# Expert-block index bookkeeping: the gather index, scatter index and combine weight get separate buffers, and the waits around them are rearranged

A Trainium2 kernel in raw Bass, reviewed for correctness before it was run.

## The reference

~~~python
import jax, jax.numpy as jnp
from jax import lax
import numpy as np
D_MODEL = 1024
BATCH = 1
SEQ = 512
DEPTH = 1
CHUNK = 64
MIX_WIDTH = D_MODEL
GM_WIDTH = MIX_WIDTH // 2
GM_BLOCK = 128
GM_GROUPS = 4
GM_CH = GM_WIDTH // GM_GROUPS
MLA_HEADS = 8
QK_NOPE = 64
QK_ROPE = 32
QK_DIM = QK_NOPE + QK_ROPE
V_DIM = 64
MLA_WIDTH = MLA_HEADS * V_DIM
Q_LORA = 384
KV_LORA = 256
ROPE_THETA = 10000.0
Q_BLOCK = 128
IN_COLS = 2 * GM_WIDTH + Q_LORA + KV_LORA + QK_ROPE
N_EXPERTS = 64
TOP_K = 8
N_GROUPS = 8
TOPK_GROUPS = 4
EXPERT_FF = 256
SHARED_FF = 256
ROUTED_SCALE = 2.5
EXPERT_BLOCK = 8
EPS = 1e-6
kernel_name = "hybrid_gmlp_mla_moe_adaln_trunk"
def rms_norm(x, g):
    xf = x.astype(jnp.float32)
    y = xf * lax.rsqrt(jnp.mean(xf * xf, axis=-1, keepdims=True) + EPS)
    return (y * g.astype(jnp.float32)).astype(x.dtype)
def layer_norm(x, g, b):
    xf = x.astype(jnp.float32)
    mu = jnp.mean(xf, axis=-1, keepdims=True)
    xc = xf - mu
    y = xc * lax.rsqrt(jnp.mean(xc * xc, axis=-1, keepdims=True) + EPS)
    return (y * g.astype(jnp.float32) + b.astype(jnp.float32)).astype(x.dtype)
def rope_tables(positions):
    inv_freq = 1.0 / (ROPE_THETA ** (jnp.arange(0, QK_ROPE, 2, dtype=jnp.float32) / QK_ROPE))
    ang = positions.astype(jnp.float32)[..., None] * inv_freq
    return jnp.cos(ang)[:, :, None, :], jnp.sin(ang)[:, :, None, :]
def apply_rope(x, cos, sin):
    xf = x.astype(jnp.float32)
    x1, x2 = jnp.split(xf, 2, axis=-1)
    return jnp.concatenate([x1 * cos - x2 * sin, x1 * sin + x2 * cos], axis=-1).astype(x.dtype)
def gmlp_mixer(uv, ln_g, ln_b, w_s, b_s):
    B, S, _ = uv.shape
    uv = jax.nn.gelu(uv, approximate=False)
    u, v = jnp.split(uv, 2, axis=-1)
    v = v.reshape(B, S // GM_BLOCK, GM_BLOCK, GM_GROUPS, GM_CH)
    v = layer_norm(v, ln_g, ln_b)
    mask = jnp.tril(jnp.ones((GM_BLOCK, GM_BLOCK), dtype=w_s.dtype))
    ws = w_s * mask
    gate = jnp.einsum('gts,bnsgc->bntgc', ws, v) + b_s.T[:, :, None]
    return u * gate.reshape(B, S, GM_WIDTH)
def chunk_causal_attention(q, k, v):
    B, S, H, Dq = q.shape
    nb = S // Q_BLOCK
    scale = QK_DIM ** -0.5
    k_chunk = jnp.arange(S) // CHUNK
    qb = jnp.moveaxis(q.reshape(B, nb, Q_BLOCK, H, Dq), 1, 0)
    def block(args):
        q_blk, i = args
        q_chunk = (i * Q_BLOCK + jnp.arange(Q_BLOCK)) // CHUNK
        s = jnp.einsum('bqhd,bkhd->bhqk', q_blk, k).astype(jnp.float32) * scale
        allowed = k_chunk[None, :] <= q_chunk[:, None]
        s = jnp.where(allowed, s, -jnp.inf)
        p = jax.nn.softmax(s, axis=-1).astype(v.dtype)
        return jnp.einsum('bhqk,bkhd->bqhd', p, v)
    out = lax.map(block, (qb, jnp.arange(nb)))
    return jnp.moveaxis(out, 0, 1).reshape(B, S, H, v.shape[-1])
def mla_mixer(q_lat, kv_lat, k_pe, cos, sin, q_a_g, w_q_up, kv_a_g, w_kv_up, q_norm_g, k_norm_g):
    B, S, _ = q_lat.shape
    q = (rms_norm(q_lat, q_a_g) @ w_q_up).reshape(B, S, MLA_HEADS, QK_DIM)
    kv = (rms_norm(kv_lat, kv_a_g) @ w_kv_up).reshape(B, S, MLA_HEADS, QK_NOPE + V_DIM)
    k_nope, v = kv[..., :QK_NOPE], kv[..., QK_NOPE:]
    k_pe_h = jnp.broadcast_to(k_pe[:, :, None, :], (B, S, MLA_HEADS, QK_ROPE))
    k = jnp.concatenate([k_nope, k_pe_h], axis=-1)
    q = rms_norm(q, q_norm_g)
    k = rms_norm(k, k_norm_g)
    q = jnp.concatenate([q[..., :QK_NOPE], apply_rope(q[..., QK_NOPE:], cos, sin)], axis=-1)
    k = jnp.concatenate([k[..., :QK_NOPE], apply_rope(k[..., QK_NOPE:], cos, sin)], axis=-1)
    out = chunk_causal_attention(q, k, v)
    return out.reshape(B, S, MLA_WIDTH)
def moe_ffn(h, w_router, router_bias, w_gate, w_up, w_down, ws_gate, ws_up, ws_down):
    B, S, D = h.shape
    t = h.reshape(-1, D)
    n_tok = t.shape[0]
    scores = jax.nn.sigmoid((t @ w_router).astype(jnp.float32))
    biased = scores + router_bias.astype(jnp.float32)
    grp = biased.reshape(n_tok, N_GROUPS, N_EXPERTS // N_GROUPS)
    grp_score = jnp.sum(lax.top_k(grp, 2)[0], axis=-1)
    _, gidx = lax.top_k(grp_score, TOPK_GROUPS)
    gmask = jnp.sum(jax.nn.one_hot(gidx, N_GROUPS, dtype=jnp.float32), axis=-2)
    emask = jnp.repeat(gmask, N_EXPERTS // N_GROUPS, axis=-1) > 0
    _, eidx = lax.top_k(jnp.where(emask, biased, -jnp.inf), TOP_K)
    w = jnp.take_along_axis(scores, eidx, axis=-1)
    w = w / jnp.sum(w, axis=-1, keepdims=True) * ROUTED_SCALE
    combine = jnp.sum(jax.nn.one_hot(eidx, N_EXPERTS, dtype=jnp.float32) * w[..., None], axis=1)
    combine = combine.astype(t.dtype)
    routed = jnp.zeros_like(t)
    for e0 in range(0, N_EXPERTS, EXPERT_BLOCK):
        sl = slice(e0, e0 + EXPERT_BLOCK)
        hg = jnp.einsum('nd,edf->nef', t, w_gate[sl])
        hu = jnp.einsum('nd,edf->nef', t, w_up[sl])
        hw = jax.nn.silu(hg) * hu * combine[:, sl, None]
        routed = routed + jnp.einsum('nef,efd->nd', hw, w_down[sl])
    shared = (jax.nn.silu(t @ ws_gate) * (t @ ws_up)) @ ws_down
    return (routed + shared).reshape(B, S, D)
def setup_inputs(seed: int = 0) -> dict:
    key = jax.random.key(seed)
    ks = jax.random.split(key, 32)
    L, D = DEPTH, D_MODEL
    def nrm(k, shape, scale):
        return jax.random.normal(k, shape, dtype=jnp.float32) * scale
    def gain(k, shape):
        return 1.0 + 0.02 * jax.random.normal(k, shape, dtype=jnp.float32)
    offset = jax.random.randint(ks[2], (BATCH, 1), 0, 256, dtype=jnp.int32) * CHUNK
    positions = offset + jnp.arange(SEQ, dtype=jnp.int32)[None, :]
    return {
        "x": nrm(ks[0], (BATCH, SEQ, D), 1.0),
        "c": nrm(ks[1], (BATCH, D), 1.0),
        "positions": positions,
        "norm_mix_g": gain(ks[3], (L, D)),
        "norm_ffn_g": gain(ks[4], (L, D)),
        "w_ada": nrm(ks[5], (L, D, 6 * D), 0.5 * D ** -0.5),
        "b_ada": nrm(ks[6], (L, 6 * D), 0.02),
        "w_in": nrm(ks[7], (L, D, IN_COLS), D ** -0.5),
        "gm_ln_g": gain(ks[8], (L, GM_GROUPS, GM_CH)),
        "gm_ln_b": nrm(ks[9], (L, GM_GROUPS, GM_CH), 0.02),
        "gm_ws": nrm(ks[10], (L, GM_GROUPS, GM_BLOCK, GM_BLOCK), GM_BLOCK ** -0.5),
        "gm_bs": gain(ks[11], (L, GM_GROUPS, GM_BLOCK)),
        "q_a_g": gain(ks[12], (L, Q_LORA)),
        "w_q_up": nrm(ks[13], (L, Q_LORA, MLA_HEADS * QK_DIM), Q_LORA ** -0.5),
        "kv_a_g": gain(ks[14], (L, KV_LORA)),
        "w_kv_up": nrm(ks[15], (L, KV_LORA, MLA_HEADS * (QK_NOPE + V_DIM)), KV_LORA ** -0.5),
        "q_norm_g": gain(ks[16], (L, QK_DIM)),
        "k_norm_g": gain(ks[17], (L, QK_DIM)),
        "out_norm_g": gain(ks[18], (L, MIX_WIDTH)),
        "w_out": nrm(ks[19], (L, MIX_WIDTH, D), MIX_WIDTH ** -0.5),
        "w_router": nrm(ks[20], (L, D, N_EXPERTS), D ** -0.5),
        "router_bias": nrm(ks[21], (L, N_EXPERTS), 0.01),
        "w_exp_gate": nrm(ks[22], (L, N_EXPERTS, D, EXPERT_FF), D ** -0.5),
        "w_exp_up": nrm(ks[23], (L, N_EXPERTS, D, EXPERT_FF), D ** -0.5),
        "w_exp_down": nrm(ks[24], (L, N_EXPERTS, EXPERT_FF, D), EXPERT_FF ** -0.5),
        "w_sh_gate": nrm(ks[25], (L, D, SHARED_FF), D ** -0.5),
        "w_sh_up": nrm(ks[26], (L, D, SHARED_FF), D ** -0.5),
        "w_sh_down": nrm(ks[27], (L, SHARED_FF, D), SHARED_FF ** -0.5),
    }
def reference(x, c, positions, norm_mix_g, norm_ffn_g, w_ada, b_ada, w_in,
              gm_ln_g, gm_ln_b, gm_ws, gm_bs, q_a_g, w_q_up, kv_a_g, w_kv_up,
              q_norm_g, k_norm_g, out_norm_g, w_out, w_router, router_bias,
              w_exp_gate, w_exp_up, w_exp_down, w_sh_gate, w_sh_up, w_sh_down):
    cos, sin = rope_tables(positions)
    c_act = jax.nn.silu(c)
    o1 = 2 * GM_WIDTH
    o2 = o1 + Q_LORA
    o3 = o2 + KV_LORA
    for l in range(DEPTH):
        mod = c_act @ w_ada[l] + b_ada[l]
        sh1, sc1, g1, sh2, sc2, g2 = [m[:, None, :] for m in jnp.split(mod, 6, axis=-1)]
        h = rms_norm(x, norm_mix_g[l]) * (1.0 + sc1) + sh1
        proj = h @ w_in[l]
        gm_out = gmlp_mixer(proj[..., :o1], gm_ln_g[l], gm_ln_b[l], gm_ws[l], gm_bs[l])
        mla_out = mla_mixer(proj[..., o1:o2], proj[..., o2:o3], proj[..., o3:], cos, sin,
                            q_a_g[l], w_q_up[l], kv_a_g[l], w_kv_up[l], q_norm_g[l], k_norm_g[l])
        mixed = jnp.concatenate([rms_norm(gm_out, out_norm_g[l, :GM_WIDTH]),
                                 rms_norm(mla_out, out_norm_g[l, GM_WIDTH:])], axis=-1)
        x = x + g1 * (mixed @ w_out[l])
        h = rms_norm(x, norm_ffn_g[l]) * (1.0 + sc2) + sh2
        x = x + g2 * moe_ffn(h, w_router[l], router_bias[l], w_exp_gate[l], w_exp_up[l],
                             w_exp_down[l], w_sh_gate[l], w_sh_up[l], w_sh_down[l])
    return x
_drawn_inputs = setup_inputs
def setup_inputs(seed=0):
    import zlib
    import numpy as np
    out = dict(_drawn_inputs(seed))
    spreads = {}
    factors = {'norm_mix_g': 4.232,
     'gm_ln_g': 27.906,
     'gm_ln_b': 32.392,
     'gm_bs': 23.117,
     'q_a_g': 8.0,
     'kv_a_g': 4.703,
     'q_norm_g': 5.923,
     'k_norm_g': 8.0,
     'out_norm_g': 3.948,
     'norm_ffn_g': 2.926}
    for name, (base, spread) in spreads.items():
        noise = np.random.default_rng([zlib.crc32(name.encode()), seed]).standard_normal(out[name].shape)
        drawn = base * np.exp(spread * noise) if base else spread * noise
        out[name] = __import__('jax').numpy.asarray(drawn.astype(out[name].dtype))
    for name, factor in factors.items():
        out[name] = (out[name] * factor).astype(out[name].dtype)
    return out
~~~

## The kernel before

This version passed the check below.

Parts that the change does not touch are left out, as marked.

~~~python
from contextlib import ExitStack
import numpy as np
import concourse.bass as bass
from concourse import mybir
F32 = mybir.dt.float32
F32R = mybir.dt.float32r
I32 = mybir.dt.int32
ALU = mybir.AluOpType
ACT = mybir.ActivationFunctionType
AX = mybir.AxisListType
P = 128
KB = 1024
BIG = 8192.0
NEG = -1.0e30
EPS = 1e-6
CHUNK = 64
TOP_K = 8
N_GROUPS = 8
TOPK_GROUPS = 4
ROUTED_SCALE = 2.5
ROPE_THETA = 10000.0
TWO_PI = (6.28125, 0.00193500518798828125, float(2 * np.pi - 6.28125 - 0.00193500518798828125))
PI_BELOW = 3.1415925
MAGIC = 1.5 * 2.0 ** 23
def trunk_kernel(nc, a, out):
    S, D = a["x"].shape[1:]
    T = S // P
    C = D // P
    GW = a["gm_ln_g"].shape[1] * a["gm_ln_g"].shape[2]
    GG, GB = a["gm_ws"].shape[1:3]
    QL, KL = a["q_a_g"].shape[1], a["kv_a_g"].shape[1]
    QC, KC = QL // P, KL // P
    QD = a["q_norm_g"].shape[1]
    H = a["w_q_up"].shape[2] // QD
    KVD = a["w_kv_up"].shape[2] // H
    VD = (D - GW) // H
    NOPE = KVD - VD
    ROPE = QD - NOPE
    RH = ROPE // 2
    IN = a["w_in"].shape[2]
    LAT = IN - 2 * GW
    NE, _, FF = a["w_exp_gate"].shape[1:]
    FC = FF // P
    EG = NE // N_GROUPS
    BANK = 512
    ADA = a["w_ada"].shape[2] // BANK
    ADA_PE = 4
    MAXX = 32
    NSMALL = 9
    scale = float(QD) ** -0.5
    inv_freq = (1.0 / (np.float32(ROPE_THETA) ** (np.arange(0, ROPE, 2, dtype=np.float32) / np.float32(ROPE)))).astype(np.float32)
    h2_dram = nc.dram_tensor("h2_rows", [S, D], F32).ap()
    y_dram = nc.dram_tensor("expert_sums", [S + P, D], F32).ap()
    with ExitStack() as ctx:
        SLAB = 207 * KB
        ctx.enter_context(nc.sbuf_tensor("slab", [P, SLAB // 4], F32))
# ... lines 57 to 59 left out
        def sem(name):
            return ctx.enter_context(nc.semaphore(name))
        bank = [ctx.enter_context(nc.psum_tensor(f"bank{i}", [P, BANK], F32)) for i in range(8)]
# ... lines 63 to 84 left out
        NPB = 3
# ... lines 86 to 95 left out
        gffn = at("gffn", 159, [P, D])
        ws_g = at("ws_g", 159, [P, C, FF])
        ws_u = at("ws_u", 167, [P, C, FF])
        ws_d = at("ws_d", 175, [P, FC, D])
        sco = at("sco", 151, [P, T, NE])
# ... lines 101 to 119 left out
        HC = C // 2
        w_gu = [[at(f"w_gu{half}_{i}", 40 + 16 * half + 8 * i, [P, 2, HC, FF]) for i in range(2)] for half in range(2)]
        w_d = [at(f"w_d{i}", 72 + 8 * i, [P, FC, D]) for i in range(2)]
        gu_high = [at(f"gu_high{half}", kb, [P, 2, HC, FF], F32R) for half, kb in enumerate((16, 88))]
        gu_low = [at(f"gu_low{half}", kb, [P, 2, HC, FF], F32R) for half, kb in enumerate((24, 102))]
        d_high = at("d_high", 112, [P, FC, D], F32R)
        d_low = at("d_low", 120, [P, FC, D], F32R)
        oute = [at(f"oute{i}", 159 + 4 * i, [P, D]) for i in range(2)]
        pay = at("pay", 96, [P, T, NE, 2])
        selm = at("selm", 100, [P, T, NE])
        posm = at("posm", 101, [P, T, NE])
        onehot = [at(f"onehot{i}", 134 + 2 * i, [P, T, P]) for i in range(2)]
        sgate = [at(f"sgate{i}", 138 + i, [P, FF]) for i in range(2)]
        hw = [at(f"hw{i}", 140 + i, [P, FF]) for i in range(2)]
        hwT = at("hwT", 142, [P, FC, P])
        hwT_high = at("hwT_high", 175, [P, FC, P], F32R)
        hwT_low = at("hwT_low", 176, [P, FC, P], F32R)
        xe = [at(f"xe{i}", 143 + 4 * i, [P, D]) for i in range(2)]
        xeT_high = [at(f"xeT_high{i}", 151 + 16 * i, [P, C, P], F32R) for i in range(2)]
        xeT_low = [at(f"xeT_low{i}", 155 + 16 * i, [P, C, P], F32R) for i in range(2)]
# ... lines 140 to 152 left out
        part = small("part", [P, 1])
        spare = small("spare", [P, 1])
        epsc = small("epsc", [P, 1])
        freq = small("freq", [P, RH])
        cT = small("cT", [P, C])
        cact = small("cact", [P, C])
        b_ada = small("b_ada_rows", [P, BANK])
        acc = [small(f"ada_acc{i}", [P, BANK]) for i in range(2)]
        ss = small("ss", [P, T])
        lnst = small("lnst", [P, T * GG, 6])
        lnmv = small("lnmv", [P, T * GG, 2])
        latss = small("latss", [P, T, 2])
        qkss = small("qkss", [P, 2, T, H])
        oss = small("oss", [P, T, 2])
        ln_g = small("ln_g", [P, GW])
        ln_b = small("ln_b", [P, GW])
        ws_raw = small("ws_raw", [P, GG, GB])
        lsq = at("lsq", place[0], [P, QL])
        ws_low = small("ws_low", [P, GG, GB])
        bsT = small("bsT", [P, GG])
        qa_g = small("qa_g", [P, QC])
        kva_g = small("kva_g", [P, KC])
        qn_g = small("qn_g", [P, QD])
        kn_g = small("kn_g", [P, QD])
        on_g = small("on_g", [P, C])
        rbias = small("rbias", [P, NE])
        posi = small("posi", [P, T], I32)
        posf = small("posf", [P, T])
        ang = small("ang", [P, T, RH])
        turns = small("turns", [P, T, RH])
        cos = small("cos", [P, T, RH])
        sin = small("sin", [P, T, RH])
        den = small("den", [P, T, H])
        nmax = small("nmax", [P, T, H])
        src_i = [small(f"src_i{i}", [P, 2], I32) for i in range(4)]
        combw = [small(f"combw{i}", [P, 1]) for i in range(4)]
        list_i = small("list_i", [P, 2 * MAXX], I32)
        list_f = small("list_f", [P, 2 * MAXX])
        nextra = small("nextra", [P, 1], I32)
        cnt = small("cnt", [P, NE])
        posx = small("posx", [P, T])
        ld = {n: sem("ld_" + n) for n in ("x", "c", "bada", "pos", "gmix", "gffn", "small", "ws", "win", "wq", "wout", "wr", "wsh")}
        ld_ada = [sem("ld_ada0"), sem("ld_ada1")]
        (consts, dve_step, act_step, pool_step, silu_c, cbc_ok, ada_pe, ada_dve, acc_ok, ada_mm, mod_ok, g1_ok,
         g2_ok, ss_ok, std_ok, h_ok, hT_tr, hT_ok, wsT_tr, wsT_ok, proj_mm, proj_ok) = (sem(n) for n in (
            "consts", "dve_step", "act_step", "pool_step", "silu_c", "cbc_ok", "ada_pe", "ada_dve", "acc_ok", "ada_mm",
            "mod_ok", "g1_ok", "g2_ok", "ss_ok", "std_ok", "h_ok", "hT_tr", "hT_ok", "wsT_tr", "wsT_ok", "proj_mm", "proj_ok"))
        (stats_ok, lstd_ok, lrstd_ok, latn_ok, latT_tr, latT_ok, v_ok, gate_mm, gate_ok, kpe_ok, up_mm, up_ok, sq_ok,
         ssq_ok, qstd_ok, ang_ok, trig_ok, qk_ok, qkT_tr, qkT_ok) = (sem(n) for n in (
            "stats_ok", "lstd_ok", "lrstd_ok", "latn_ok", "latT_tr", "latT_ok", "v_ok", "gate_mm", "gate_ok", "kpe_ok",
            "up_mm", "up_ok", "sq_ok", "ssq_ok", "qstd_ok", "ang_ok", "trig_ok", "qk_ok", "qkT_tr", "qkT_ok"))
        (s_mm, nmax_ok, exp_ok, pT_tr, pT_ok, av_mm, o_ok, oss_ok, ostd_ok, orstd_ok, mix_ok, mixT_tr, mixT_ok, out_mm,
         x1_ok, ss2_ok, std2_ok, h2_ok, st_h2, h2T_tr, h2T_ok, rt_mm, sco_ok, selm_ok, pos_mm, pay_ok, lmat_ok, list_mm,
         list_ok) = (sem(n) for n in (
            "s_mm", "nmax_ok", "exp_ok", "pT_tr", "pT_ok", "av_mm", "o_ok", "oss_ok", "ostd_ok", "orstd_ok", "mix_ok",
            "mixT_tr", "mixT_ok", "out_mm", "x1_ok", "ss2_ok", "std2_ok", "h2_ok", "st_h2", "h2T_tr", "h2T_ok", "rt_mm",
            "sco_ok", "selm_ok", "pos_mm", "pay_ok", "lmat_ok", "list_mm", "list_ok"))
        (sgu_mm, ssilu_ok, shw_ok, shT_tr, shT_ok, sd_mm, sh_ok) = (sem(n) for n in (
            "sgu_mm", "ssilu_ok", "shw_ok", "shT_tr", "shT_ok", "sd_mm", "sh_ok"))
        ld_gu = [[sem(f"ld_gu{half}_{i}") for i in range(2)] for half in range(2)]
        ld_d = [sem("ld_d0"), sem("ld_d1")]
        ld_xe = [sem("ld_xe0"), sem("ld_xe1")]
        gu_high_ok = [sem("gu_high0_ok"), sem("gu_high1_ok")]
        gu_low_ok = [sem("gu_low0_ok"), sem("gu_low1_ok")]
        (d_high_ok, d_low_ok, xe_high_ok, xe_low_ok, hwT_high_ok, hwT_low_ok, gu_mm0, st_y, st_zero) = (sem(n) for n in (
            "d_high_ok", "d_low_ok", "xe_high_ok", "xe_low_ok", "hwT_high_ok", "hwT_low_ok", "gu_mm0", "st_y", "st_zero"))
        ld_y = [sem(f"ld_y{i}") for i in range(T)]
        (oh_ok, idx_mm, idx_ok, xe_set, xeT_tr, gu_mm, silu_ok, hw_ok, hwT_tr, d_mm, oute_a,
         oute_v, fin_ok, st_out, posx_ok) = (sem(n) for n in (
            "oh_ok", "idx_mm", "idx_ok", "xe_set", "xeT_tr", "gu_mm", "silu_ok", "hw_ok", "hwT_tr", "d_mm", "oute_a",
            "oute_v", "fin_ok", "st_out", "posx_ok"))
        def num(E, d=0):
# ... lines 225 to 231 left out
        def exists(E):
            return E[0] is not None or E[1] < NE
        def wait(eng, s, value):
            if not isinstance(value, int) or value > 0:
                eng.wait_ge(s, value)
# ... lines 237 to 239 left out
        HEAD = 4
# ... lines 241 to 257 left out
        w_ada_v = a["w_ada"][0].rearrange("(p c) n -> p c n", c=C)
        def bcast(ap, n):
            return ap.rearrange("l n -> (l n)").unsqueeze(0).to_broadcast([P, n])
        cuts = [(n0, min(n0 + BANK, IN)) for n0 in range(0, IN, BANK)]
        NB = len(cuts)
        NI = T * H
        EXTRA0 = NE // 2
        HW = HC // 2
        block = ctx.enter_context(nc.Block())
        @block.sync
        def _(sp):
# ... lines 269 to 294 left out
            def load_gate_up(e, i, half):
                for m, w in enumerate(("w_exp_gate", "w_exp_up")):
                    src = a[w][0, bass.ds(e, 1)].rearrange("o (p c) n -> p (o c) n", c=C)[:, half * HC:(half + 1) * HC, :]
                    sp.dma_start(w_gu[half][i][:, m], src).then_inc(ld_gu[half][i], 16)
            def load_down(e, i):
                sp.dma_start(w_d[i][:], a["w_exp_down"][0, bass.ds(e, 1)].rearrange("o (p c) n -> p (o c) n", c=FC)).then_inc(ld_d[i], 16)
            def down_step(E):
                wait(sp, d_low_ok, num(E, -1))
                apart(sp, "sp")
                load_down(num(E), E[1] % 2)
            def step(E):
                for half in range(2):
                    wait(sp, gu_low_ok[half], num(E, -1))
                    apart(sp, "sp")
                    load_gate_up(num(E), E[1] % 2, half)
                if not (E[0] is None and E[1] == 0):
                    down_step(after(E, -1))
                if E[0] is None and E[1] == 1:
                    for t in range(T):
                        sp.wait_ge(h2_ok, t + 1)
                        sp.dma_start(h2_dram[t * P:(t + 1) * P, :], h2[:, t]).then_inc(st_h2, 16)
            sp.wait_ge(xe_set, 2)
            for t in range(T + 1):
                sp.dma_start(y_dram[t * P:(t + 1) * P, :], xe[0][:]).then_inc(st_zero, 16)
            sp.wait_ge(out_mm, 2 * T)
            every_expert(sp, step)
            down_step((None, NE - 1))
            def extra(i):
                e = sp.value_load(list_i[0:1, bass.ds(i, 1)], min_val=0, max_val=NE - 1)
                sp.wait_ge(d_mm, i + NE)
                apart(sp, "sp")
# ... lines 326 to 329 left out
            sp.wait_ge(d_low_ok, n + NE)
            sp.wait_ge(st_y, n * 16 + 16 * NE)
            apart(sp, "sp")
            for t in range(T):
                sp.dma_start(yrows[t][:], y_dram[t * P:(t + 1) * P, :]).then_inc(ld_y[t], 16)
            for t in range(T):
                sp.wait_ge(fin_ok, t + 1)
# ... lines 337 to 339 left out
        def _(pool):
            pool.memset(ones[:], 1.0).then_inc(consts, 1)
            pool.memset(epsc[:], EPS).then_inc(consts, 1)
            pool.wait_ge(consts, 2)
            pool.affine_select(out=ident[:], in_=ones[:], compare_op=ALU.is_equal, fill=0.0, base=0, pattern=[[-1, P]], channel_multiplier=1).then_inc(consts, 1)
            pool.iota(tok[:], pattern=[[P, T]], base=0, channel_multiplier=1, allow_small_or_imprecise_dtypes=True).then_inc(consts, 1)
            for i in range(RH):
                last = pool.memset(freq[:, i:i + 1], float(inv_freq[i]))
            last.then_inc(consts, 1)
            pool.affine_select(out=tri[:], in_=ones[:], compare_op=ALU.is_gt, fill=0.0, base=0, pattern=[[1, P]], channel_multiplier=-1).then_inc(consts, 1)
            pool.affine_select(out=gtri[:], in_=ones[:, 0:N_GROUPS ** 2].rearrange("p (a b) -> p a b", a=N_GROUPS), compare_op=ALU.is_gt, fill=0.0, base=0,
                               pattern=[[1, N_GROUPS], [-1, N_GROUPS]], channel_multiplier=0).then_inc(consts, 1)
            pool.iota(iota[:], pattern=[[1, P]], base=0, channel_multiplier=0, allow_small_or_imprecise_dtypes=True).then_inc(consts, 1)
            pool.iota(part[:], pattern=[[0, 1]], base=0, channel_multiplier=1, allow_small_or_imprecise_dtypes=True).then_inc(consts, 1)
            pool.iota(spare[:], pattern=[[0, 1]], base=S, channel_multiplier=1, allow_small_or_imprecise_dtypes=True).then_inc(consts, 1)
            pool.wait_ge(ld["ws"], 16)
            pool.affine_select(out=ws_low[:], in_=ws_raw[:], compare_op=ALU.is_ge, fill=0.0, base=0, pattern=[[0, GG], [-1, GB]], channel_multiplier=1).then_inc(consts, 1)
            for t in range(T):
                pool.wait_ge(proj_ok, (t + 1) * NB)
                if t == 0:
                    pool.wait_ge(proj_mm, T * NB)
                pool.tensor_copy(k[:, t, :, NOPE:QD], lat[:, t, QL + KL:LAT].unsqueeze(1).to_broadcast([P, H, ROPE])).then_inc(kpe_ok, 1)
            pool.wait_ge(mixT_tr, C)
            for i in range(2):
                pool.memset(xe[i][:], 0.0).then_inc(xe_set, 1)
            pool.wait_ge(selm_ok, 1)
            pool.iota(eblk[:, 0], pattern=[[0, 3], [1, NE]], base=0, channel_multiplier=0, allow_small_or_imprecise_dtypes=True)
            pool.iota(eblk[:, 1], pattern=[[P, 3], [0, NE]], base=P, channel_multiplier=0, allow_small_or_imprecise_dtypes=True).then_inc(pool_step, 1)
            pool.wait_ge(st_h2, 16 * T)
            last_row = pool.to_reg(S - 1)
            last_result = pool.to_reg(S + P - 1)
            def gather(j, i):
                apart(pool, "pool")
                pool.indirect_dma_start(xe[i][:], None, h2_dram, bass.IndirectOffsetOnAxis(ap=src_i[j][:, 0:1], axis=0),
                                        bounds_check=last_row, oob_is_err=False).then_inc(ld_xe[i], 16)
            def scatter(j, i):
                apart(pool, "pool")
                pool.indirect_dma_start(y_dram, bass.IndirectOffsetOnAxis(ap=src_i[j][:, 1:2], axis=0), oute[i][:], None,
                                        bounds_check=last_result, oob_is_err=False, compute_op=ALU.add).then_inc(st_y, 16)
            pool.wait_ge(xe_set, 2)
            pool.wait_ge(st_zero, 16 * (T + 1))
            for r in range(3):
                pool.wait_ge(idx_ok, r + 1)
                if r == 2:
                    pool.wait_ge(xeT_tr, 1)
                gather(r % 4, r % 2)
            def step(E):
                G = after(E, 3)
                if exists(G):
                    pool.wait_ge(idx_ok, num(G, 1))
                    pool.wait_ge(xeT_tr, num(G, -1))
                    gather(G[1] % 4, G[1] % 2)
                pool.wait_ge(oute_a, num(E, 1))
                pool.wait_ge(oute_v, num(E, 1))
                wait(pool, st_y, times(num(E), 16))
                scatter(E[1] % 4, E[1] % 2)
            every_expert(pool, step)
            def extra(i):
                pool.wait_ge(idx_ok, i + (NE + 1))
                gather(0, 0)
                pool.wait_ge(oute_a, i + (NE + 1))
                pool.wait_ge(oute_v, i + (NE + 1))
                pool.wait_ge(st_y, i * 16 + 16 * NE)
                scatter(0, 0)
            extra_blocks(pool, extra)
        @block.tensor
        def _(pe):
            def bias_row(j):
                pe.matmul(bank[j % 2][:], ident[0:ADA, j:j + 1].to_broadcast([ADA, P]), b_ada[0:ADA, :], start=False, stop=True).then_inc(ada_mm, 1)
            pe.wait_ge(consts, 3)
            pe.wait_ge(cbc_ok, 1)
            pe.wait_ge(ld["bada"], 16)
            for j in range(ADA_PE):
                pe.wait_ge(ld_ada[j % 2], 16 * (j // 2 + 1))
                if j >= 2:
                    pe.wait_ge(mod_ok, j - 1)
                for c in range(C):
                    last = pe.matmul(bank[j % 2][:], cbc[:, c, :], ada_w[j % 2][:, c, :], start=(c == 0), stop=False)
                last.then_inc(ada_pe, 1)
                bias_row(j)
            pe.wait_ge(consts, 11)
            for g in range(GG):
                last = pe.transpose(bank[2][:, g * GB:(g + 1) * GB], ws_low[:, g, :], ident[:])
            last.then_inc(wsT_tr, 1)
            for t in range(T):
                pe.wait_ge(h_ok, t + 1)
                for half in range(2):
                    i = 2 * t + half
                    if i >= 4:
                        pe.wait_ge(hT_ok, i - 3)
                    for c4 in range(4):
                        last = pe.transpose(bank[4 + i % 4][:, c4 * P:(c4 + 1) * P], h[:, t, half * 4 + c4::C], ident[:])
                    last.then_inc(hT_tr, 1)
            pe.wait_ge(ld["win"], 16)
            pe.wait_ge(hT_ok, 2 * T)
# ... lines 435 to 465 left out
            HQ, HK = H // 2 * QD, H // 2 * KVD
# ... lines 467 to 549 left out
            def shared_gu(t):
                if t >= 2:
                    pe.wait_ge(shw_ok, t - 1)
                for m, w in enumerate((ws_g, ws_u)):
                    for c in range(C):
                        last = pe.matmul(bank[t % 2][:, m * FF:(m + 1) * FF], h2T[:, c, t * P:(t + 1) * P], w[:, c, :], start=(c == 0), stop=(c == C - 1))
                last.then_inc(sgu_mm, 1)
            def shared_hT(t):
                pe.wait_ge(shw_ok, t + 1)
                for j in range(FC):
                    last = pe.transpose(bank[7][:, j * P:(j + 1) * P], hw[t % 2][:, j::FC], ident[:])
                last.then_inc(shT_tr, 1)
            def shared_down(t):
# ... lines 563 to 581 left out
            def indices(i, e, n):
                pe.wait_ge(oh_ok, n + 1)
                wait(pe, idx_ok, n)
                for t in range(T):
                    last = pe.matmul(bank[6][:, 0:2], onehot[i][:, t, :], pay[:, t, bass.ds(e, 1), :].rearrange("p o c -> p (o c)"), start=(t == 0), stop=(t == T - 1))
                last.then_inc(idx_mm, 1)
            def rows_T(i, loads, n):
                pe.wait_ge(ld_xe[i], loads)
                wait(pe, xe_high_ok, times(n, 2))
                wait(pe, xe_low_ok, times(n, 2))
                for c in range(C):
                    last = pe.transpose(bank[c // 4][:, c % 4 * P:(c % 4 + 1) * P], xe[i][:, c::C], ident[:])
                last.then_inc(xeT_tr, 1)
            def three_passes(dst, xh, xl, wh, wl, start, stop):
# ... lines 596 to 598 left out
            def gate_up(i, n, before):
                pe.wait_ge(xe_low_ok, times(n, 2) + 2)
                wait(pe, hw_ok, before)
                for half in range(2):
                    pe.wait_ge(gu_low_ok[half], n + 1)
# ... lines 604 to 607 left out
            def hidden_T(i, n):
                pe.wait_ge(hw_ok, n + 1)
                wait(pe, hwT_low_ok, n)
                for j in range(FC):
                    last = pe.transpose(bank[7][:, j * P:(j + 1) * P], hw[i][:, j::FC], ident[:])
                last.then_inc(hwT_tr, 1)
            def down(n):
                pe.wait_ge(d_low_ok, n + 1)
                pe.wait_ge(hwT_low_ok, n + 1)
                wait(pe, oute_a, n)
                wait(pe, oute_v, n)
                for m in range(2):
                    cols = slice(m * BANK, (m + 1) * BANK)
# ... lines 621 to 623 left out
            def rows_T_of(E):
                rows_T(E[1] % 2, times(pairs(E), 16), num(E))
            def gate_up_of(E):
                gate_up(E[1] % 2, num(E), num(E, -1))
# ... lines 628 to 631 left out
            pe.wait_ge(lmat_ok, 1)
            pe.wait_ge(idx_ok, 3)
            pe.matmul(bank[6][:, 0:2 * MAXX], ones[0:MAXX, :], lmat[0:MAXX], start=True, stop=True).then_inc(list_mm, 1)
            for t in range(T):
# ... lines 636 to 655 left out
            def extra(i):
                e = pe.value_load(list_i[0:1, bass.ds(i, 1)], min_val=0, max_val=NE - 1)
                n = i + NE
                indices(0, e, n)
# ... lines 660 to 665 left out
        def _(act):
# ... lines 667 to 732 left out
            HH = H // 2
# ... lines 734 to 798 left out
            def shared_silu(t):
                act.wait_ge(sgu_mm, t + 1)
                if t >= 2:
                    act.wait_ge(shw_ok, t - 1)
                act.activation(sgate[t % 2][:], bank[t % 2][:, 0:FF], ACT.Silu).then_inc(ssilu_ok, 1)
            def shared_hT_copy(t):
                act.wait_ge(shT_tr, t + 1)
# ... lines 806 to 814 left out
            def gate_up_high(half, i, loads, n):
                act.wait_ge(ld_gu[half][i], loads)
                wait(act, (gu_mm0, gu_mm)[half], n)
                for m in range(2):
                    act.copy(gu_high[half][:, m], w_gu[half][i][:, m]).then_inc(gu_high_ok[half], 1)
            def down_high(i, loads, n):
                act.wait_ge(ld_d[i], loads)
                wait(act, d_mm, n)
                for m in range(2):
                    act.copy(d_high[:, m], w_d[i][:, m]).then_inc(d_high_ok, 1)
# ... lines 825 to 828 left out
            def silu(i, n, free):
                act.wait_ge(gu_mm, n + 1)
                wait(act, hw_ok, free)
                act.activation(sgate[i][:], bank[2 + i][:, 0:FF], ACT.Silu).then_inc(silu_ok, 1)
            def hidden_high(n):
                act.wait_ge(hwT_tr, n + 1)
                wait(act, d_mm, n)
                act.copy(hwT_high[:], bank[7][:, 0:FC * P].rearrange("p (j n) -> p j n", j=FC)).then_inc(hwT_high_ok, 1)
            def out_copy(i, n, stores):
                act.wait_ge(d_mm, n + 1)
                wait(act, st_y, stores)
                act.copy(oute[i][:, 0:BANK], bank[4][:]).then_inc(oute_a, 1)
            def gate_up_high_of(half, E):
                gate_up_high(half, E[1] % 2, times(pairs(E), 32), num(E))
            def down_high_of(E):
                down_high(E[1] % 2, times(pairs(E), 16), num(E))
            def rows_high_of(E):
                if not (E[0] is None and E[1] < 2):
# ... lines 847 to 860 left out
            def step(E):
# ... lines 862 to 868 left out
                if exists(E2):
                    gate_up_high_of(1, E2)
                out_copy(E[1] % 2, num(E), times(num(E, -1), 16))
                if exists(E1):
                    down_high_of(E1)
            every_expert(act, step)
            def extra(i):
# ... lines 876 to 881 left out
                hidden_high(n)
                out_copy(0, n, i * 16 + 16 * NE)
            extra_blocks(act, extra)
        @block.vector
        def _(dve):
# ... lines 887 to 899 left out
            for piece in TWO_PI:
                link(dve.scalar_tensor_tensor(ang[:], turns[:], -piece, ang[:], ALU.mult, ALU.add))
            link(dve.tensor_scalar(ang[:], ang[:], PI_BELOW, -PI_BELOW, ALU.min, ALU.max))
            link(dve.scalar_tensor_tensor(turns[:], ang[:], -1.0, ang[:], ALU.mult, ALU.max))
            dve.tensor_scalar(turns[:], turns[:], -1.0, float(np.pi / 2), ALU.mult, ALU.add).then_inc(ang_ok, 1)
# ... lines 905 to 1067 left out
            link(dve.tensor_tensor(comb[:], selm[:], sco[:], ALU.mult))
            link(dve.tensor_reduce(wsum[:], comb[:], AX.X, ALU.add))
            link(dve.reciprocal(wsum[:], wsum[:]))
            link(dve.scalar_tensor_tensor(pay[:, :, :, 1], comb[:], ROUTED_SCALE, wsum[:].unsqueeze(2).to_broadcast([P, T, NE]), ALU.mult, ALU.mult))
            link(dve.memset(zero[:], 0.0))
            link(dve.tensor_scalar(pay[:, :, :, 0], tok[:].unsqueeze(2).to_broadcast([P, T, NE]), -BIG, None, ALU.add))
            def shared_hidden(t):
                dve.wait_ge(ssilu_ok, t + 1)
                if t >= 2:
                    dve.wait_ge(shT_tr, t - 1)
                dve.tensor_tensor(hw[t % 2][:], bank[t % 2][:, FF:2 * FF], sgate[t % 2][:], ALU.mult).then_inc(shw_ok, 1)
            def shared_out(t):
                dve.wait_ge(sd_mm, t + 1)
                for m in range(2):
                    last = dve.tensor_tensor(xtmp[:, m * BANK:(m + 1) * BANK], bank[2 + m][:], mod[:, GATE2, m * BANK:(m + 1) * BANK], ALU.mult)
                link(last)
                dve.tensor_tensor(x[:, t], x[:, t], xtmp[:], ALU.add).then_inc(sh_ok, 1)
                dve.wait_ge(sh_ok, t + 1)
            shared_hidden(0)
            dve.wait_ge(pos_mm, 1)
            pos = bank[6][:, 0:T * NE].rearrange("p (t e) -> p t e", t=T)
            dve.tensor_copy(cnt[:], bank[6][:, T * NE:(T + 1) * NE])
            link(dve.scalar_tensor_tensor(posm[:], pos, 1.0, selm[:], ALU.add, ALU.mult))
            dve.tensor_scalar(posm[:], posm[:], -1.0, None, ALU.add).then_inc(pay_ok, 1)
            dve.wait_ge(pay_ok, 1)
            iota_b = iota[:].unsqueeze(1).to_broadcast([P, T, P])
            def one_hot(i, slots, n):
                wait(dve, idx_mm, n + (-1))
                dve.tensor_tensor(onehot[i][:], slots.to_broadcast([P, T, P]), iota_b, ALU.is_equal).then_inc(oh_ok, 1)
            def index_rows(j, n):
                dve.wait_ge(idx_mm, n + 1)
                dve.tensor_scalar(src_i[j][:, 0:1], bank[6][:, 0:1], BIG, None, ALU.add)
                dve.tensor_scalar(src_i[j][:, 1:2], bank[6][:, 0:1], BIG, spare[:], ALU.add, ALU.min)
                dve.tensor_copy(combw[j][:], bank[6][:, 1:2]).then_inc(idx_ok, 1)
            def lowered(low, whole, high):
                return dve.tensor_tensor(low, whole, high.bitcast(F32), ALU.subtract)
            def gate_up_low(half, i, n):
                wait(dve, (gu_mm0, gu_mm)[half], n)
                for m in range(2):
                    dve.wait_ge(gu_high_ok[half], times(n, 2) + (m + 1))
                    last = lowered(gu_low[half][:, m], w_gu[half][i][:, m], gu_high[half][:, m])
                last.then_inc(gu_low_ok[half], 1)
            def down_low(i, n):
                wait(dve, d_mm, n)
                for m in range(2):
                    dve.wait_ge(d_high_ok, times(n, 2) + (m + 1))
                    last = lowered(d_low[:, m], w_d[i][:, m], d_high[:, m])
                last.then_inc(d_low_ok, 1)
            def rows_low(i, n):
                for m in range(2):
                    dve.wait_ge(xe_high_ok, times(n, 2) + (m + 1))
                    lowered(xeT_low[i][:, m * HC:(m + 1) * HC, :], bank[m][:].rearrange("p (c n) -> p c n", c=HC), xeT_high[i][:, m * HC:(m + 1) * HC, :]).then_inc(xe_low_ok, 1)
            def hidden(j, i, n):
                dve.wait_ge(silu_ok, n + 1)
                wait(dve, hwT_tr, n + (-1))
                dve.scalar_tensor_tensor(hw[i][:], bank[2 + i][:, FF:2 * FF], combw[j][:], sgate[i][:], ALU.mult, ALU.mult).then_inc(hw_ok, 1)
            def hidden_low(n):
                wait(dve, d_mm, n)
                dve.wait_ge(hwT_high_ok, n + 1)
                lowered(hwT_low[:], bank[7][:, 0:FC * P].rearrange("p (j n) -> p j n", j=FC), hwT_high[:]).then_inc(hwT_low_ok, 1)
            def out_copy(i, n, stores):
                dve.wait_ge(d_mm, n + 1)
                wait(dve, st_y, stores)
                dve.tensor_copy(oute[i][:, BANK:D], bank[5][:]).then_inc(oute_v, 1)
            def one_hot_of(E):
                one_hot(E[1] % 2, posm[:, :, bass.ds(num(E), 1)], num(E))
            def gate_up_low_of(half, E):
                gate_up_low(half, E[1] % 2, num(E))
            def rows_low_of(E):
                if not (E[0] is None and E[1] < 2):
                    dve.wait_ge(gu_mm, num(E, -1))
                rows_low(E[1] % 2, num(E))
            one_hot_of((None, 0))
            one_hot_of((None, 1))
            index_rows(0, 0)
            one_hot_of((None, 2))
            index_rows(1, 1)
            dve.wait_ge(pool_step, 1)
            for b in range(3):
                last = dve.tensor_scalar(flag[:, b * NE:(b + 1) * NE], cnt[:], float((b + 1) * P) + 0.5, None, ALU.is_gt)
            link(last)
            link(dve.tensor_tensor_scan(runs[:], flag[:], zero[:], 0.0, ALU.add, ALU.add))
            dve.tensor_copy(nextra[:], runs[:, 3 * NE - 1:3 * NE]).then_inc(list_ok, 1)
            dve.wait_ge(list_ok, 1)
            link(dve.tensor_scalar(runs[:], runs[:], part[:], 1.0, ALU.subtract, ALU.is_equal))
            link(dve.tensor_tensor(flag[:], flag[:], runs[:], ALU.mult))
            for s in range(2):
                link(dve.tensor_tensor_reduce(ltmp[:], flag[:], eblk[:, s].rearrange("p b e -> p (b e)"), 1.0, 0.0, ALU.mult, ALU.add, lcol[:, s:s + 1]))
            for s in range(2):
                last = dve.tensor_scalar(lmat[0:MAXX, s, :], ident[0:MAXX, 0:MAXX], lcol[0:MAXX, s:s + 1], None, ALU.mult)
            last.then_inc(lmat_ok, 1)
            index_rows(2, 2)
            one_hot_of((None, 3))
            dve.wait_ge(list_mm, 1)
            dve.tensor_copy(list_i[:], bank[6][:, 0:2 * MAXX])
            dve.tensor_copy(list_f[:], bank[6][:, 0:2 * MAXX]).then_inc(list_ok, 1)
            shared_hidden(1)
            for t in range(T):
                shared_out(t)
                if t + 2 < T:
                    shared_hidden(t + 2)
            gate_up_low_of(0, (None, 0))
            gate_up_low_of(1, (None, 0))
            rows_low_of((None, 0))
            down_low(0, 0)
            gate_up_low_of(0, (None, 1))
            hidden(0, 0, 0)
            gate_up_low_of(1, (None, 1))
            rows_low_of((None, 1))
            def step(E):
                E1, E2, E3, E4 = (after(E, d) for d in (1, 2, 3, 4))
                hidden_low(num(E))
                if exists(E2):
                    rows_low_of(E2)
                if exists(E4):
                    one_hot_of(E4)
                if exists(E3):
                    wait(dve, st_y, times(num(E), 16))
                    index_rows(E3[1] % 4, num(E3))
                if exists(E2):
                    gate_up_low_of(0, E2)
                if exists(E1):
                    hidden(E1[1] % 4, E1[1] % 2, num(E1))
                if exists(E2):
                    gate_up_low_of(1, E2)
                out_copy(E[1] % 2, num(E), times(num(E, -1), 16))
                if exists(E1):
                    down_low(E1[1] % 2, num(E1))
            every_expert(dve, step)
            def extra(i):
                e = dve.value_load(list_i[0:1, bass.ds(i, 1)], min_val=0, max_val=NE - 1)
                n = i + NE
                dve.wait_ge(st_y, i * 16 + 16 * NE)
                dve.wait_ge(idx_mm, n)
                dve.tensor_scalar(posx[:], posm[:, :, bass.ds(e, 1)].rearrange("p t o -> p (t o)"), list_f[:, bass.ds(i + MAXX, 1)], None, ALU.subtract).then_inc(posx_ok, 1)
                dve.wait_ge(posx_ok, i + 1)
                one_hot(0, posx[:].unsqueeze(2), n)
                index_rows(0, n)
                gate_up_low(0, 0, n)
                gate_up_low(1, 0, n)
                down_low(0, n)
                rows_low(0, n)
                hidden(0, 0, n)
                hidden_low(n)
                out_copy(0, n, i * 16 + 16 * NE)
            extra_blocks(dve, extra)
            for t in range(T):
                dve.wait_ge(ld_y[t], 16)
                link(dve.tensor_tensor(yrows[t][:], yrows[t][:], mod[:, GATE2], ALU.mult))
                dve.tensor_tensor(x[:, t], x[:, t], yrows[t][:], ALU.add).then_inc(fin_ok, 1)
def times(n, by):
    return n * by
def kernel(**inputs):
    import concourse.bacc as bacc
    from concourse.bass_utils import run_bass_kernel_spmd
    nc = bacc.Bacc("TRN2", target_bir_lowering=False, num_devices=1)
    arrays = {f"in_{name}": np.ascontiguousarray(v) for name, v in inputs.items()}
    aps = {name: nc.dram_tensor(f"in_{name}", inputs[name].shape, mybir.dt.from_np(arrays[f"in_{name}"].dtype), kind="ExternalInput").ap() for name in inputs}
    out = nc.dram_tensor("out", inputs["x"].shape, F32, kind="ExternalOutput").ap()
    trunk_kernel(nc, aps, out)
    r = run_bass_kernel_spmd(nc, [arrays], core_ids=[0])
    return r.results[0]["out"]
~~~

## The change

Each expert block needs a gather row index, a combine weight and a scatter row index. The scatter index used to share `src_i` with the gather index, so the vector engine had to wait for an earlier scatter before it could prepare the block three ahead. The change keeps the raw list entry and weight in a four-deep `slots` buffer and derives the scatter index late, into a two-deep `dst_i` that is recycled together with `oute`. The `st_y` wait in front of `index_rows` can then go, so in step E index preparation and the gather of block E+3 no longer stall behind the completion of the scatter of block E-1.

~~~diff
--- before.py
+++ after.py
@@ -183,10 +183,11 @@
         cos = small("cos", [P, T, RH])
         sin = small("sin", [P, T, RH])
         den = small("den", [P, T, H])
         nmax = small("nmax", [P, T, H])
-        src_i = [small(f"src_i{i}", [P, 2], I32) for i in range(4)]
-        combw = [small(f"combw{i}", [P, 1]) for i in range(4)]
+        src_i = [small(f"src_i{i}", [P, 1], I32) for i in range(4)]
+        slots = [small(f"slots{i}", [P, 2]) for i in range(4)]
+        dst_i = [small(f"dst_i{i}", [P, 1], I32) for i in range(2)]
         list_i = small("list_i", [P, 2 * MAXX], I32)
         list_f = small("list_f", [P, 2 * MAXX])
         nextra = small("nextra", [P, 1], I32)
         cnt = small("cnt", [P, NE])
@@ -369,13 +370,13 @@
             last_row = pool.to_reg(S - 1)
             last_result = pool.to_reg(S + P - 1)
             def gather(j, i):
                 apart(pool, "pool")
-                pool.indirect_dma_start(xe[i][:], None, h2_dram, bass.IndirectOffsetOnAxis(ap=src_i[j][:, 0:1], axis=0),
+                pool.indirect_dma_start(xe[i][:], None, h2_dram, bass.IndirectOffsetOnAxis(ap=src_i[j][:], axis=0),
                                         bounds_check=last_row, oob_is_err=False).then_inc(ld_xe[i], 16)
-            def scatter(j, i):
+            def scatter(i):
                 apart(pool, "pool")
-                pool.indirect_dma_start(y_dram, bass.IndirectOffsetOnAxis(ap=src_i[j][:, 1:2], axis=0), oute[i][:], None,
+                pool.indirect_dma_start(y_dram, bass.IndirectOffsetOnAxis(ap=dst_i[i][:], axis=0), oute[i][:], None,
                                         bounds_check=last_result, oob_is_err=False, compute_op=ALU.add).then_inc(st_y, 16)
             pool.wait_ge(xe_set, 2)
             pool.wait_ge(st_zero, 16 * (T + 1))
             for r in range(3):
@@ -391,17 +392,17 @@
                     gather(G[1] % 4, G[1] % 2)
                 pool.wait_ge(oute_a, num(E, 1))
                 pool.wait_ge(oute_v, num(E, 1))
                 wait(pool, st_y, times(num(E), 16))
-                scatter(E[1] % 4, E[1] % 2)
+                scatter(E[1] % 2)
             every_expert(pool, step)
             def extra(i):
                 pool.wait_ge(idx_ok, i + (NE + 1))
                 gather(0, 0)
                 pool.wait_ge(oute_a, i + (NE + 1))
                 pool.wait_ge(oute_v, i + (NE + 1))
                 pool.wait_ge(st_y, i * 16 + 16 * NE)
-                scatter(0, 0)
+                scatter(0)
             extra_blocks(pool, extra)
         @block.tensor
         def _(pe):
             def bias_row(j):
@@ -1095,11 +1096,10 @@
                 wait(dve, idx_mm, n + (-1))
                 dve.tensor_tensor(onehot[i][:], slots.to_broadcast([P, T, P]), iota_b, ALU.is_equal).then_inc(oh_ok, 1)
             def index_rows(j, n):
                 dve.wait_ge(idx_mm, n + 1)
-                dve.tensor_scalar(src_i[j][:, 0:1], bank[6][:, 0:1], BIG, None, ALU.add)
-                dve.tensor_scalar(src_i[j][:, 1:2], bank[6][:, 0:1], BIG, spare[:], ALU.add, ALU.min)
-                dve.tensor_copy(combw[j][:], bank[6][:, 1:2]).then_inc(idx_ok, 1)
+                dve.tensor_scalar(src_i[j][:], bank[6][:, 0:1], BIG, None, ALU.add)
+                dve.tensor_copy(slots[j][:], bank[6][:, 0:2]).then_inc(idx_ok, 1)
             def lowered(low, whole, high):
                 return dve.tensor_tensor(low, whole, high.bitcast(F32), ALU.subtract)
             def gate_up_low(half, i, n):
                 wait(dve, (gu_mm0, gu_mm)[half], n)
@@ -1118,17 +1118,19 @@
                     dve.wait_ge(xe_high_ok, times(n, 2) + (m + 1))
                     lowered(xeT_low[i][:, m * HC:(m + 1) * HC, :], bank[m][:].rearrange("p (c n) -> p c n", c=HC), xeT_high[i][:, m * HC:(m + 1) * HC, :]).then_inc(xe_low_ok, 1)
             def hidden(j, i, n):
                 dve.wait_ge(silu_ok, n + 1)
+                dve.wait_ge(idx_ok, n + 1)
                 wait(dve, hwT_tr, n + (-1))
-                dve.scalar_tensor_tensor(hw[i][:], bank[2 + i][:, FF:2 * FF], combw[j][:], sgate[i][:], ALU.mult, ALU.mult).then_inc(hw_ok, 1)
+                dve.scalar_tensor_tensor(hw[i][:], bank[2 + i][:, FF:2 * FF], slots[j][:, 1:2], sgate[i][:], ALU.mult, ALU.mult).then_inc(hw_ok, 1)
             def hidden_low(n):
                 wait(dve, d_mm, n)
                 dve.wait_ge(hwT_high_ok, n + 1)
                 lowered(hwT_low[:], bank[7][:, 0:FC * P].rearrange("p (j n) -> p j n", j=FC), hwT_high[:]).then_inc(hwT_low_ok, 1)
-            def out_copy(i, n, stores):
+            def out_copy(j, i, n, stores):
                 dve.wait_ge(d_mm, n + 1)
                 wait(dve, st_y, stores)
+                dve.tensor_scalar(dst_i[i][:], slots[j][:, 0:1], BIG, spare[:], ALU.add, ALU.min)
                 dve.tensor_copy(oute[i][:, BANK:D], bank[5][:]).then_inc(oute_v, 1)
             def one_hot_of(E):
                 one_hot(E[1] % 2, posm[:, :, bass.ds(num(E), 1)], num(E))
             def gate_up_low_of(half, E):
@@ -1181,17 +1183,16 @@
                     rows_low_of(E2)
                 if exists(E4):
                     one_hot_of(E4)
                 if exists(E3):
-                    wait(dve, st_y, times(num(E), 16))
                     index_rows(E3[1] % 4, num(E3))
                 if exists(E2):
                     gate_up_low_of(0, E2)
                 if exists(E1):
                     hidden(E1[1] % 4, E1[1] % 2, num(E1))
                 if exists(E2):
                     gate_up_low_of(1, E2)
-                out_copy(E[1] % 2, num(E), times(num(E, -1), 16))
+                out_copy(E[1] % 4, E[1] % 2, num(E), times(num(E, -1), 16))
                 if exists(E1):
                     down_low(E1[1] % 2, num(E1))
             every_expert(dve, step)
             def extra(i):
@@ -1208,9 +1209,9 @@
                 down_low(0, n)
                 rows_low(0, n)
                 hidden(0, 0, n)
                 hidden_low(n)
-                out_copy(0, n, i * 16 + 16 * NE)
+                out_copy(0, 0, n, i * 16 + 16 * NE)
             extra_blocks(dve, extra)
             for t in range(T):
                 dve.wait_ge(ld_y[t], 16)
                 link(dve.tensor_tensor(yrows[t][:], yrows[t][:], mod[:, GATE2], ALU.mult))
~~~

## The check

The check is the build for the chip, then a run in the instruction-level simulator with its race detector on. The run must end, and the outputs must be finite and agree with the reference within bounds. The ways it can end:

A. it passes
B. a data race: two accesses to the same memory (SBUF, PSUM or DRAM) that nothing orders, a PSUM bank conflict among them
C. a semaphore race: a wait that different increments can meet, or an increment or clear that is not ordered with a wait and can change what the wait sees
D. deadlock or hang: instructions wait on each other for ever, whether the build finds the cycle, the simulator stops, or the run times out
E. NaN or inf turns up in an output or on the way
F. wrong values: finite, but they differ from the reference by more than the check allows
G. a read of memory that was never written or still holds another tile's data, or an access out of bounds
H. the build refuses the kernel: no space, an operand or instruction that the hardware rules do not allow, or a check of the builder such as low-precision accumulation
I. the chip stops the program with an error

## The review, before the run

The places that can break, in order of risk:

**`slots[j]` rewritten after its last read (least trusted).**
- At step E, `index_rows(E3[1] % 4, ...)` writes `slots[(E+3)%4]`, the slot of block E-1.
- Its weight column was read by `hidden` of E-1 in step E-2. That read is closed by `hw_ok`, `hidden_T`, `hwT_tr`, `hwT_high_ok` and the wait in `hidden_low` of E-1.
- Its index column was read in `out_copy` of E-1, at the end of step E-1. The deleted `wait(dve, st_y, times(num(E), 16))` used to cover this through `oute_v`, the scatter and `st_y`.
- Now `oute_v` = E is awaited only by the scatter of E-1 and by `down` of E. The tensor engine's step is not shown, and `down` of E probably follows the index matmul that `index_rows` awaits.
- What certainly remains is program order on one engine: a read, then a write several vector instructions later. The Trainium skill (VectorE page) documents the same-engine hazard as read-after-write, which this is not.
- The kernel does guard some write-after-read pairs, such as `dve.wait_ge(list_ok, 1)` before `runs` is overwritten. A strict detector could therefore object here.

**`slots` read after write on the vector engine.**
- `hidden` now has `dve.wait_ge(idx_ok, n + 1)`, and only `index_rows` increments `idx_ok`, once per block.
- For n=0 it needs 1, and three `index_rows` have already run. In `extra`, n+1 is reached by the `index_rows(0, n)` just before.
- `out_copy` of a block always follows its `hidden`, so its read is covered too.

**`dst_i[i]` (safe).**
- The scatter of E-2 reads the slot that `out_copy` of E rewrites.
- `wait(dve, st_y, stores)` comes first with 16*(E-1), so scatters 0 to E-2 have landed.
- In `extra` the value is `i * 16 + 16 * NE`, which means every earlier scatter.
- For the scatter's own read, the `dst_i` write precedes the `oute_v` copy on the in-order vector engine, and Pool waits `oute_v` at `num(E, 1)`. The old `index_rows` relied on the same pattern, with one increment on the last of three instructions.

**`src_i[j]` without the `st_y` wait (safe).**
- Only the gather reads it now.
- The gather of E-1 finished before `rows_T` (`ld_xe`). That precedes `xe_high_ok`, which the vector engine waited for in `rows_low` of E-1, well before step E.

**Bank 6 (safe).** Both reads in `index_rows` come before or at the instruction that raises `idx_ok`, and the tensor engine waits `idx_ok` at n before overwriting the bank.

**Semaphore counts and deadlock (safe).** `idx_ok`, `oute_v` and `st_y` get the same increments per block as before. The added wait is always met by earlier vector work, and one wait is gone, so no new cycle arises. Pool still keeps one scatter in flight with `wait(pool, st_y, times(num(E), 16))`.

**Slot indices (safe).** `out_copy(E[1] % 4, E[1] % 2, ...)` matches `index_rows(E3[1] % 4, ...)` and `hidden(E1[1] % 4, ...)`. Extra blocks use slot 0 for everything. The parameter `slots` of `one_hot` shadows the list only inside that function.

**Values (safe).** `slots` is an fp32 copy of the same PSUM words, and `dst_i` uses the same add of BIG and min with `spare`. Empty rows still give 8192 for the gather (skipped) and S+p for the scatter (a dump row within S+P). `slots[j][:, 1:2]` is a legal [P, 1] scalar.

**Space.** Per partition the old buffers took 4*8 + 4*4 = 48 bytes. The new ones take 16 + 32 + 8 = 56, so eight more bytes unless `small` pads. The limit of `small` is not shown, so a small risk remains.

The one suspicion without a visible semaphore is the same-engine rewrite of `slots`. In-order execution makes it harmless to the values, and it is more likely than not accepted.

Chances: A 54%, B 37%, C 2%, D 2%, E 0.5%, F 1%, G 1%, H 2%, I 0.5%.

Forecast: A.

## The result

The version failed with a data race.

~~~text
RaceCondition: Single-core race (core 0)
WRITE(slots0_193) without proper synchronization with prior op READ(slots0_193) which is DVE instruction #467, but this WRITE is only synchronized with DVE instructions through #464.
Prior Instruction I-4517 : DVE TensorScalarPtr wait:S[d_mm]>=1 out=[dt.int32@dst_i0_197_set:[[1, 128], [1, 1]]] in=[dt.float32@slots0_193_set:[[2, 128], [1, 1]], 8192, dt.float32@spare_155_set:[[1, 128], [1, 1]]] op0=AluOpType.add reverse0=False op1=AluOpType.min reverse1=False apply_transpose=False is_tensor_scalar_addr=False is_scalar_tensor_tensor=False is_tensor_tensor_scan=False negate_second_output=False 
Current Instruction I-4536 : DVE TensorCopy out=[dt.float32@slots0_193_set:[[2, 128], [1, 2]]] in=[dt.float32@bank6_set:[[512, 128], [1, 2]]]  update:S[idx_ok]++1
~~~

## The repair

A later version passed the same check. Against the failing version:

~~~diff
--- before.py
+++ after.py
@@ -1178,18 +1178,19 @@
             rows_low_of((None, 1))
             def step(E):
                 E1, E2, E3, E4 = (after(E, d) for d in (1, 2, 3, 4))
                 hidden_low(num(E))
                 if exists(E2):
                     rows_low_of(E2)
                 if exists(E4):
                     one_hot_of(E4)
                 if exists(E3):
+                    wait(dve, oute_v, num(E))
                     index_rows(E3[1] % 4, num(E3))
                 if exists(E2):
                     gate_up_low_of(0, E2)
                 if exists(E1):
                     hidden(E1[1] % 4, E1[1] % 2, num(E1))
                 if exists(E2):
                     gate_up_low_of(1, E2)
                 out_copy(E[1] % 4, E[1] % 2, num(E), times(num(E, -1), 16))
                 if exists(E1):
~~~

## Why

**The fault.** `slots[j][:, 0:1]` gained a new, late reader. That reader is the first instruction of `out_copy`: `dve.tensor_scalar(dst_i[i][:], slots[j][:, 0:1], BIG, spare[:], ALU.add, ALU.min)`. The same change deleted `wait(dve, st_y, times(num(E), 16))` in front of `index_rows`, which later rewrites the slot. Nothing was put in its place.

**The trip, counted out.**
- The prior instruction writes `dst_i0`, reads `slots0` and waits `S[d_mm]>=1`. In `out_copy` the wait is `n + 1`, so n = 0: this is `out_copy(0, 0, 0, ...)` of step 0.
- The current instruction is the `tensor_copy` of `index_rows` into `slots0`. The next write of that slot is for block 4, and `index_rows(E3[1] % 4, ...)` handles block 4 in step E = 1.
- From the code, the vector instructions between them are the `oute` copy, two of `down_low`, `hidden_low`, two of `rows_low`, `one_hot` and the `src_i` write. That is eight instructions, all on one engine.

**Why the order stops at #464.** The read is #467. Counting vector instructions back from it, #466 and #465 are the two subtractions of `gate_up_low_of(1, E2)`, and #464 is `hidden` of block 1.

That `hidden` raises `hw_ok`. The tensor engine waits for it in `hidden_T`, the scalar engine then waits `hwT_tr`, and `hidden_low` in step 1 waits `hwT_high_ok` at 2. This chain comes back to the vector engine carrying everything up to #464 and nothing later. The mapping of #464 is a count that fits the message; the tool does not name the instruction.

The other waits do not reach #467. `index_rows(0, 4)` waits `idx_mm` at 5, and that matmul needs `oh_ok` at 5 and `idx_ok` at 4, both raised before #464. `down` of block 1 does wait `oute_v` at 1, but the vector engine meets its `d_mm` only in `out_copy` of step 1, after the rewrite.

**Why the earlier version passed.** At E = 1 the deleted wait asked for `st_y` >= 16, the landed scatter of block 0. Pool issues that scatter only after `oute_v` >= 1. Its stated use was protecting the scatter index in `src_i`, but it also ordered the vector engine behind its own `out_copy`. `combw`, the old weight buffer, was read only in `hidden`, which the `hw_ok` chain already covered.

**The repair.** One line, `wait(dve, oute_v, num(E))`, stands before `index_rows`. At E = 1 it waits for `oute_v` >= 1. That increment sits on the `oute` copy, which follows the `slots` read on the same in-order engine. In general it waits for `out_copy` of block E-1, the previous holder of slot `(E+3) % 4`. At E = 0 the value is 0 and `wait` emits nothing; the slot for block 3 is then fresh.

This is a real ordering, not a silenced check. It cannot deadlock, because the increment comes earlier on the same engine. It also does not wait for a scatter, so the removed `st_y` wait stays removed. Extra blocks needed no change: `extra` keeps `dve.wait_ge(st_y, i * 16 + 16 * NE)`, which implies every earlier `oute_v`.

No other line changed in the repair. The `dst_i` buffers, the `idx_ok` wait in `hidden` and the index arithmetic are the same in the version that passed.

## On a chip

Probably only the checker objects: read and write sit on one in-order engine with eight vector instructions between them. The Trainium skill's VectorE page reports stale same-engine read-after-write that one intervening vector instruction removes, but it has no measurement of a later instruction's write overtaking an earlier instruction's read. If that ever happened, block 0's sums would be scattered to block 4's rows.

## The review in hindsight

The review named the cause and the place: it put `slots[j]` rewritten after `out_copy` first, saw that the deleted `st_y` wait had covered it, and saw that only program order remained. It still forecast A, with B at 37%.

The step that went wrong is "In-order execution makes it harmless to the values, and it is more likely than not accepted." That answers a question about the chip, while the check asks whether a semaphore orders the two accesses. The remark that the skill's hazard is "read-after-write, which this is not" was true, but it likewise said nothing about the detector.

The code held the evidence, and the review quoted part of it. `dve.wait_ge(list_ok, 1)` stands between the vector engine's read of `runs` and its own rewrite of `runs`. `dve.wait_ge(sh_ok, t + 1)` stands between the read of `xtmp` and the next `shared_out` that rewrites it. In both, a vector instruction raises a semaphore and the same engine then waits for it, before a rewrite of a buffer just read. That pattern suggests the check demands such waits, and it should have moved the forecast to B.

## What to carry to other kernels

When a wait is deleted, list everything it ordered, including pairs on the waiting engine that it ordered only through another engine. When a buffer gains a later reader, find again the semaphore that leads from that read to the next write. In this run the race detector did not accept program order on the vector engine for a write after a read, even with eight instructions between. In the repair it accepted an existing increment, raised by the vector instruction right after the read and awaited by the same engine just before the rewrite.
